# A change to a kernel

A Trainium2 kernel in Tile. Each change is traced through the code before it is run; then its result is given, and at the end why.

## The inputs

From the reference program:

~~~python
D_MODEL = 1024
BATCH = 1
SEQ = 256
DEPTH = 2
N_MIXERS = 4
RMS_EPS = 1e-6
LN_EPS = 1e-5
NEG_INF = -1e30
BIG = 1e9
D_FF = -(-8 * D_MODEL // (3 * 256)) * 256
CONV_WIDTH = 31
NSA_HEAD_DIM = 64
NSA_HEADS = D_MODEL // NSA_HEAD_DIM
NSA_KV_GROUPS = 4
NSA_CMP_BLOCK = 32
NSA_CMP_STRIDE = 16
NSA_SLC_BLOCK = 64
NSA_TOP_N = 16
NSA_LOCAL_BLOCKS = 2
NSA_WINDOW = 512
NSA_Q_CHUNK = 32
NSA_PROJ = NSA_HEADS * NSA_HEAD_DIM + 6 * NSA_KV_GROUPS * NSA_HEAD_DIM + 3 * NSA_HEADS
ROPE_THETA = 500000.0
ROPE_DIMS = NSA_HEAD_DIM // 4
S5_GROUP = 16
S5_STATE = 64
S5_N_GROUPS = D_MODEL // S5_GROUP
POOL_WINDOWS = (2, 4, 8, 16)
POOL_GROUP = D_MODEL // len(POOL_WINDOWS)
N_A_LAYERS = DEPTH // 2
N_B_LAYERS = DEPTH - N_A_LAYERS
N_META = 16
EPS = 1e-6
NEG_INF_2 = -1e30
D_FF_2 = 2816
GLA_HEADS = 4
GLA_DK = D_MODEL // 2 // GLA_HEADS
GLA_DV = D_MODEL // GLA_HEADS
GLA_QK = GLA_HEADS * GLA_DK
GLA_V = GLA_HEADS * GLA_DV
GLA_RANK = 16
GLA_TAU = 16.0
CHUNK = 64
N_Q_HEADS = 16
def setup_inputs(seed=0):
    out = dict(first_inputs(seed))
    for name, value in second_inputs(seed + 1).items():
        if name != "x":
            out[name + "_2"] = value
    return out
def setup_inputs(seed=0):
    import zlib
    import numpy as np
    out = dict(_drawn_inputs(seed))
    spreads = {}
    factors = {'nsa_q_gain': 8.0,
     'nsa_k_gain': 8.0,
     'nsa_cmp_pos': 6.304,
     'nsa_cmp_b1': 5.514,
     'gla_norm_2': 14.813,
     'kv_norm_2': 14.544,
     'swa_sinks_2': 48.154}
    for name, (base, spread) in spreads.items():
        noise = np.random.default_rng([zlib.crc32(name.encode()), seed]).standard_normal(out[name].shape)
        drawn = base * np.exp(spread * noise) if base else spread * noise
        out[name] = __import__('jax').numpy.asarray(drawn.astype(out[name].dtype))
    for name, factor in factors.items():
        out[name] = (out[name] * factor).astype(out[name].dtype)
    return out
~~~

## The kernel

This version passes the check below. Parts that the changes do not touch are left out, as marked.

~~~python
import math
from contextlib import ExitStack, contextmanager, nullcontext
import numpy as np
import concourse.bacc as _bacc
import concourse.bass as bass
import concourse.tile as tile
from concourse import mybir
F32 = mybir.dt.float32
F32R = mybir.dt.float32r
BF16 = mybir.dt.bfloat16
I32 = mybir.dt.int32
AF = mybir.ActivationFunctionType
ALU = mybir.AluOpType
AX = mybir.AxisListType
PSUM = bass.MemoryType.PSUM
P = 128
D = 1024
KD = D // P
SEQ = 256
NM = 16
L2 = SEQ + NM
FF = 2816
MF = FF // P
UW = 2048
CW = 31
EPS = 1e-6
LN_EPS = 1e-5
NEG = -1e30
def fm_units(w, order=None):
    k, m = w.shape
    t = w.reshape(k // P, P, m // P, P)
    if order is not None:
        t = t[:, :, order]
    t = t.transpose(2, 0, 1, 3).reshape(-1, UW // P, P, P)
    return np.ascontiguousarray(t.transpose(0, 2, 1, 3).reshape(-1, P, UW))
def tm_units(w):
    k, m = w.shape
    t = w.reshape(k // 512, 4, P, m // 512, 512).transpose(3, 0, 2, 1, 4)
    return np.ascontiguousarray(t.reshape(-1, P, UW))
def out_units(w):
    w = w.reshape(2, 2, 4, 64, D).transpose(0, 2, 1, 3, 4).reshape(2, 512, D)
    return [fm_units(x) for x in w]
def pairs(n):
    return [i // 2 + (i % 2) * (n // 2) for i in range(n)]
def cols(v):
    v = np.asarray(v)
    return np.moveaxis(v.reshape(v.shape[:-1] + (v.shape[-1] // P, P)), -1, 0)
# ... lines 48 to 105 left out
def shape_consts():
# ... lines 107 to 135 left out
    o["rep"] = np.tile(np.eye(16, dtype=f), (1, 8))
    o["trig"] = np.ascontiguousarray(np.broadcast_to(tab, (P, 16)))
    return o
TAPS = {
    0: (("dve", 0, 16), ("pool", 16, 31)),
    1: (("dve", 0, 31),),
    2: (("pool", 0, 31),),
    3: (("dve", 0, 31),),
    4: (("dve", 0, 31),),
    5: (("pool", 0, 23), ("dve", 23, 31)),
    6: (("pe", 0, 31),),
    7: (("pe", 0, 12), ("dve", 12, 24), ("pool", 24, 31)),
}
BANKS = dict.fromkeys("abcd", 2)
COMMON = ("fg", "fs", "fu", "sq", "sqacc", "rv", "ry", "rq", "r", "rr", "rtok", "pv", "tl")
class Pre:
    def __init__(self, b, src, gi, T, cols=None):
        self.b, self.src, self.gi, self.T, self.cols = b, src, gi, T, cols
        self.hi, self.lo, self.acc, self.k = [], [], None, 0
    def feed(self):
        b, k, T = self.b, self.k, self.T
        nc = b.nc
        s = self.src[k]
        hi = b.t(b.gp, [P, L2], F32R, "ghi")[:, :T]
        lo = b.t(b.gp, [P, L2], F32R, "glo")[:, :T]
        g = b.gains[:, self.gi, k:k + 1]
        i = nc.scalar.activation(hi, s, AF.Copy, scale=g)
        self.last = i, nc.vector.scalar_tensor_tensor(lo, s, g, hi.bitcast(F32), op0=ALU.mult, op1=ALU.subtract)
        self.hi.append(hi)
        self.lo.append(lo)
        sq = b.small("sq", bufs=3)[:, :T]
        nc.scalar.activation(sq, s, AF.Square)
# ... lines 168 to 172 left out
            self.r = b.rsqrt(self.acc, T, b.eps)
        else:
            self.r = b.small("rtok", 4)[:, :len(self.cols)]
            b.pow_rsqrt(self.r, self.acc, len(self.cols), 1.0)
    def all(self):
        for _ in range(KD):
            self.feed()
        return self
class LazyJobs:
    def __init__(self, makers):
        self.makers, self.made = makers, {}
    def __len__(self):
        return len(self.makers)
    def __getitem__(self, i):
        if i not in self.made:
            self.made[i] = self.makers[i]()
        return self.made[i]
NSA_PLAN = (28, 10, 10, 12, 12, 12, 12, 16, 8, 12, 12, 4, 0, 0, 0, 0, 2, 4, 0, 9, 0, 9, 2, 0, 0, 2, 4, 4, 2)
NSA_EVENTS = (("w0", 2), ("w1", 2), ("kv2", 4), ("kv0", 7), ("c0", 9), ("c1", 9), ("c", 11), ("q1", 10), ("p01", 12),
              ("p00", 12), ("f01", 14), ("d01", 15), ("f00", 15), ("d00", 17), ("p11", 14), ("p10", 17), ("f11", 21),
              ("f10", 23), ("d11", 27), ("d10", 28))
SWA_PLAN = (24, 6, 8, 10, 0, 0, 0, 0, 0, 0, 10, 2, 8, 8, 12)
SWA_EVENTS = (("q1", 4), ("m11", 5), ("m10", 5), ("f01", 7), ("d01", 8), ("f00", 8), ("d00", 10), ("f11", 13), ("d11", 16),
              ("f10", 15), ("d10", 16))
GLA_PLAN = (25, 4, 12, 12, 12)
NBG = 4
SLAG = 3
NLAG = 3
BGA = 2
BGD = 4
BGPOOL = False
NP = 1
NDUM = 20
NWARM = 28
class B:
    def __init__(self, tc, nc, a, ctx):
        self.tc, self.nc, self.a = tc, nc, a
        pool = lambda **k: ctx.enter_context(tc.tile_pool(**k))
        self.cp = pool(name="const", bufs=1)
        self.wp = pool(name="w", bufs=3)
        self.hp = pool(name="h", bufs=1)
        self.gp = pool(name="g", bufs=KD)
        self.sp = pool(name="small", bufs=1)
        self.pp = pool(name="ps", bufs=1, space=PSUM)
        self.nu = 0
        self.cur = None
        self.n = 0
        self.fence = None
        self.pin = False
        self.ahead, self.slow = [], False
    def name(self, s):
        self.n += 1
        return f"{s}_{self.n}"
    def t(self, pool, shape, dt=F32, tag=None, **k):
        return pool.tile(shape, dt, tag=tag, name=self.name(tag), **k)
    def small(self, tag, n=L2, dt=F32, **k):
        return self.t(self.sp if tag in COMMON else self.ph, [P, n], dt, tag, **k)
    def big(self, *shape, tag="big", dt=F32, parts=P):
        return self.t(self.bp, [P] + list(shape), dt, tag, bufs=self.nbig[tag])[:parts]
    @contextmanager
    def phase(self, name, psum, **nbig):
        with ExitStack() as ctx:
            pool = lambda **k: ctx.enter_context(self.tc.tile_pool(reuse_waits="tile", **k))
            self.nps, self.nbig = psum, nbig
            self.nth = {}
            self.bp = pool(name=name + "_big", bufs=1)
            self.ph = pool(name=name + "_ph", bufs=2)
            yield
    def ps(self, use="pm"):
        n = self.nth.get(use, 0)
        self.nth[use] = n + 1
        groups = self.nps[use]
        tag = groups[n % len(groups)]
        return self.t(self.pp, [P, 512], F32, "ps" + tag, bufs=BANKS[tag])
    def after(self, i):
        return nullcontext() if i is None else self.tc.issue_after(i.ins)
    def pe(self, fn, *a, **k):
        with self.after(self.pe_last if self.pin else None):
            i = fn(*a, **k)
        if self.pin:
            self.pe_last = i
        return i
    def mm(self, *a, **k):
        return self.pe(self.nc.tensor.matmul, *a, **k)
    @contextmanager
    def pinned(self):
        self.pin, self.pe_last = True, None
        yield
        self.pin = self.slow = False
    def consts(self):
        nc = self.nc
        c = self.cp
        self.h = []
        self.gains = self.t(c, [P, 17, KD], tag="gains")
        nc.scalar.dma_start(self.gains, self.a["gains"])
        for i, q in enumerate((nc.sync, nc.scalar)):
            h = self.t(self.hp, [P, 4, L2], tag=f"h{i}")
            q.dma_start(h, self.a["hT"][:, i])
            self.h += [h[:, k] for k in range(4)]
        self.eps = self.t(c, [P, 1], tag="eps")
        nc.gpsimd.memset(self.eps, EPS)
        self.table(self.eps)
        self.idle = self.t(c, [P, 2 * P], BF16, "idle")
        nc.gpsimd.memset(self.idle, 0.0)
        self.keep_clock(NWARM)
        self.convc = self.small("convc", 36 * KD, bufs=1)
        self.ident = self.t(c, [P, P], tag="ident")
        self.mean = self.t(c, [P, P], tag="mean")
        nc.gpsimd.memset(self.mean, 1.0 / D)
        self.lneps = self.t(c, [P, 1], tag="lneps")
        nc.gpsimd.memset(self.lneps, LN_EPS)
        self.mcol = self.t(c, [P, 1], tag="mcol")
        nc.gpsimd.memset(self.mcol, 1.0 / D)
        self.mhalf = self.t(c, [P, 16], tag="mhalf")
        nc.gpsimd.memset(self.mhalf, -0.5)
# ... lines 288 to 304 left out
        nc.gpsimd.tensor_copy(self.identb, self.ident)
        self.attmask = self.t(c, [P, 272], I32, "attmask")
        nc.sync.dma_start(self.attmask, self.a["attmask"])
        self.meandv = self.t(c, [P, P], tag="meandv")
        nc.gpsimd.memset(self.meandv, 1.0 / 256)
        self.reset = self.t(c, [P, L2], tag="reset")
        nc.gpsimd.memset(self.reset, 1.0)
        for i in (0, 16, 80, 144, 208):
            nc.gpsimd.memset(self.reset[:, i:i + 1], 0.0)
    def fetch(self, cols=UW, src=None):
        nc = self.nc
        order = ()
        if self.fence is not None:
            self.fence[0] -= 1
            if self.fence[0] < 0:
                order = self.fence[1]
                self.fence = None
        raw = self.t(self.wp, [P, cols], F32, "raw")
        hi = self.t(self.wp, [P, cols], F32R, "whi")
        lo = self.t(self.wp, [P, cols], F32R, "wlo")
        if src is None:
            src = self.a["wall"][self.nu]
            self.nu += 1
        nc.sync.dma_start(raw, src)
        eng = nc.gpsimd if self.slow and BGPOOL else nc.vector
        def piece(i, n, wide):
            def f(*after):
                with ExitStack() as ctx:
                    for x in after + tuple(order):
                        ctx.enter_context(self.after(x))
                    q = slice(i * n, (i + 1) * n)
                    if wide:
                        nc.scalar.activation(hi[:, q], raw[:, q], AF.Copy)
                    else:
                        eng.tensor_sub(lo[:, q], raw[:, q], hi[:, q].bitcast(F32))
            return f
        work = []
        if self.slow:
            na = cols // BGA
            nd = cols // BGD
            for i in range(BGA):
                work += [piece(i, na, True)] + [piece(j, nd, False) for j in range(i * BGD // BGA, (i + 1) * BGD // BGA)]
        else:
            for i in range(2):
                work += [piece(i, cols // 2, True), piece(2 * i, cols // 4, False), piece(2 * i + 1, cols // 4, False)]
        return hi, lo, work
    def unit(self, *what):
        u = self.ahead.pop(0) if self.ahead else self.fetch(*what)
        while u[2]:
            u[2].pop(0)()
        if self.pin:
            while len(self.ahead) < 2:
                self.ahead.append(self.fetch())
                if not self.slow:
                    self.background(6)
        return u[:2]
    def background(self, n, *after):
        for u in self.ahead:
            while u[2] and n:
                u[2].pop(0)(*after)
                n -= 1
    def raw(self, pieces):
        raw = self.t(self.wp, [P, UW], F32, "raw")
        w = UW // pieces
        for i in range(pieces):
            self.nc.sync.dma_start(raw[:, i * w:(i + 1) * w], self.a["wall"][self.nu][:, i * w:(i + 1) * w])
        self.nu += 1
        return raw
    def wtile(self):
        if self.cur is None or self.cur[2] == UW // P:
            hi, lo = self.unit()
            self.cur = [hi, lo, 0]
        i = self.cur[2]
        self.cur[2] += 1
        return self.cur[0][:, i * P:(i + 1) * P], self.cur[1][:, i * P:(i + 1) * P]
    def linear(self, nm, nk, T, xhi, xlo, evac):
        nc = self.nc
        for m in range(nm):
            ps = self.ps()
            for k in range(nk):
                hi, lo = self.wtile()
                nc.tensor.matmul(ps[:, :T], lhsT=hi, rhs=xhi[k], start=(k == 0), stop=False)
                nc.tensor.matmul(ps[:, :T], lhsT=hi, rhs=xlo[k], start=False, stop=False)
                nc.tensor.matmul(ps[:, :T], lhsT=lo, rhs=xhi[k], start=False, stop=(k == nk - 1))
            evac(m, ps[:, :T])
    def split(self, hi, lo, src):
        i = self.nc.scalar.activation(hi, src, AF.Copy)
        return i, self.nc.vector.tensor_sub(lo, src, hi.bitcast(F32))
    def acc_mean(self, acc, s, k, T, cols=None):
        nc = self.nc
# ... lines 395 to 400 left out
        if cols is not None:
            ps = self.ps("aux")[:, :len(cols)]
            for i, c in enumerate(cols):
                nc.tensor.matmul(ps[:, i:i + 1], lhsT=acc[:, c:c + P], rhs=self.mcol, start=True, stop=False)
                nc.tensor.matmul(ps[:, i:i + 1], lhsT=s[:, c:c + P], rhs=self.mcol, start=False, stop=True)
            return ps
        ps = self.ps("aux")[:, :T]
        nc.tensor.matmul(ps, lhsT=self.mean, rhs=acc, start=True, stop=False)
        self.last_mean = nc.tensor.matmul(ps, lhsT=self.mean, rhs=s, start=False, stop=True)
        return ps
    def keep_clock(self, n, after=None):
        ps = self.ps("aux")
        with self.after(after):
            for i in range(n):
                self.nc.tensor.matmul(ps[:, :2 * P], lhsT=self.idle[:, :P], rhs=self.idle, start=(i == 0), stop=(i == n - 1))
    def table(self, after, fn=AF.Abs_reciprocal_sqrt):
        t = self.small("tl", 1)
        return self.nc.scalar.activation(t, after[:, :1], fn)
    def rsqrt(self, ps, T, eps, tag="r", half=1.0):
        nc = self.nc
        y = self.small("ry")[:, :T]
        nc.scalar.activation(y, ps, AF.Abs_reciprocal_sqrt, bias=eps, scale=1.0)
# ... lines 423 to 428 left out
        r = self.small(tag)[:, :T]
        nc.vector.scalar_tensor_tensor(r, q, 1.5 * half, y, op0=ALU.add, op1=ALU.mult)
        return r
    def pow_rsqrt(self, out, src, n, scale):
        nc = self.nc
        v = self.small("pv", 16)[:, :n]
        nc.vector.tensor_scalar(v, src, scale, EPS, op0=ALU.mult, op1=ALU.add)
        nc.gpsimd.tensor_tensor(out=out, in0=v, in1=self.mhalf[:, :n], op=ALU.pow)
    def residual(self, src, T, pre):
        nc = self.nc
        def done(m, ps):
            nc.vector.tensor_add(src[m], src[m], ps)
            pre.feed()
        return done
    def postnorm(self, src, gi, T, half, then):
        nc = self.nc
        st = {"acc": None, "y": []}
        def done(m, ps, part=None):
# ... lines 447 to 454 left out
            nc.scalar.activation(sq, ps, AF.Square)
            nc.vector.tensor_scalar(y, ps, self.gains[:, gi, m:m + 1], None, op0=ALU.mult)
            if m == 0:
                self.table(y)
# ... lines 459 to 464 left out
            for k in range(KD):
# ... lines 466 to 468 left out
                i = then(k)
                if k == 3 and i is not None:
                    self.fence = [2, i]
        return done
    def ffn(self, pre, done):
        nc = self.nc
        T = pre.T
# ... lines 476 to 479 left out
        def evac(m, ps):
# ... lines 481 to 491 left out
            nc.vector.tensor_mul(u, ps, st["s"])
            hi, lo = big[0][:, i % 4, :T], big[1][:, i % 4, :T]
            self.split(hi, lo, u)
            hhi.append(hi)
            hlo.append(lo)
        self.linear(2 * MF, KD, T, pre.hi, pre.lo, evac)
        self.linear(KD, MF, T, hhi, hlo, done)
    def conv(self, src, done):
        nc = self.nc
        T = SEQ
        H = CW - 1
# ... lines 503 to 513 left out
        for i, eng in enumerate((nc.gpsimd, nc.vector)):
# ... lines 515 to 522 left out
        ms = self.ps("aux")[:, :T]
# ... lines 524 to 530 left out
        def taps_dve(c, j0, j1, bias):
            u = us[c]
            acc = self.big(T, tag="cy")
            if bias:
                nc.vector.tensor_scalar(acc, u[:, j0:j0 + T], wd[:, c, j0:j0 + 1], cc[:, 2, c:c + 1],
                                        op0=ALU.mult, op1=ALU.add)
            else:
                nc.vector.tensor_scalar(acc, u[:, j0:j0 + T], wd[:, c, j0:j0 + 1], None, op0=ALU.mult)
            for j in range(j0 + 1, j1):
                nc.vector.scalar_tensor_tensor(acc, u[:, j:j + T], wd[:, c, j:j + 1], acc, op0=ALU.mult, op1=ALU.add)
            return acc
        def taps_pool(c, j0, j1, bias):
            u = us[c]
            acc = self.big(T, tag="cy")
            if bias:
                nc.scalar.activation(acc, u[:, j0:j0 + T], AF.Identity, bias=cc[:, 2, c:c + 1], scale=wd[:, c, j0:j0 + 1])
            else:
                nc.scalar.activation(acc, u[:, j0:j0 + T], AF.Copy, scale=wd[:, c, j0:j0 + 1])
            for j in range(j0 + 1, j1):
                pr = self.big(T, tag="pr")
                nc.scalar.activation(pr, u[:, j:j + T], AF.Copy, scale=wd[:, c, j:j + 1])
                nc.gpsimd.tensor_add(acc, acc, pr)
            return acc
        def taps_pe(c, j0, j1, bias):
            ps = self.ps("tap")[:, :T]
            for j in range(j0, j1):
                nc.tensor.matmul(ps, lhsT=diag[c, j], rhs=us[c][:, j:j + T], start=(j == j0), stop=(j == j1 - 1))
            o = self.big(T, tag="cy")
            if bias:
                nc.scalar.activation(o, ps, AF.Identity, bias=cc[:, 2, c:c + 1], scale=1.0)
            else:
                nc.vector.tensor_copy(o, ps)
            return o
# ... lines 564 to 566 left out
        def taps(c, engines):
            for i, (e, j0, j1) in enumerate(TAPS[c]):
                if e in engines:
                    parts[c, i] = fn[e](c, j0, j1, i == 0)
# ... lines 571 to 613 left out
        mu = self.ps("aux")[:, :T]
        for k in range(KD):
            nc.tensor.matmul(mu, lhsT=self.mean, rhs=y[k], start=(k == 0), stop=(k == KD - 1))
        var = self.ps("aux")[:, :T]
# ... lines 618 to 637 left out
    def trig_tables(self):
        nc = self.nc
        v = nc.vector
        MG = float(1.5 * 2 ** 23)
# ... lines 642 to 661 left out
        def frac(o, i):
            y = self.small("ty", 8 * 3 * n, bufs=1)[:, :i.shape[1]]
            v.tensor_scalar(y, i, MG, None, op0=ALU.add)
            v.tensor_scalar(y, y, -MG, None, op0=ALU.add)
            v.tensor_sub(o, i, y)
# ... lines 667 to 669 left out
        two = self.small("ttwo", 2 * n, bufs=1)
# ... lines 671 to 675 left out
        nc.scalar.activation(cs, two, AF.Sin, scale=2.0 * math.pi)
# ... lines 677 to 683 left out
        self.rope = [out[:, tb] for tb in range(2)]
    def apply_rope(self, eng, x, nh, tab):
        a = self.small("ra", 128)[:, :nh * 16].rearrange("p (h d) -> p h d", d=16)
        b = self.small("rb", 128)[:, :nh * 16].rearrange("p (h d) -> p h d", d=16)
        bc = lambda i, lo, n: tab[:, i:i + 1, lo:lo + n].to_broadcast([P, nh, n])
        eng.tensor_mul(a, x[:, :, :16], bc(0, 0, 16))
        eng.tensor_mul(b[:, :, :8], x[:, :, 8:16], bc(1, 0, 8))
        eng.tensor_mul(b[:, :, 8:], x[:, :, :8], bc(1, 8, 8))
        eng.tensor_add(x[:, :, :16], a, b)
    def tm_chunk(self, cols, xhi, xlo, evac):
        ps = [self.ps() for _ in cols]
# ... lines 695 to 705 left out
    def fm_chunk(self, nm, nk, T, xhi, xlo, evac):
        for m in range(nm):
            ps = self.ps()[:, :T]
            for k in range(nk):
                whi, wlo = self.wtile()
                for n, (w, x) in enumerate(((whi, xhi[k]), (whi, xlo[k]), (wlo, xhi[k]))):
                    self.mm(ps, lhsT=w, rhs=x, start=(k + n == 0), stop=(k - nk + n == 1))
                    if k - nk + n == 1:
                        evac(m, ps)
                    yield
    def out_chunk(self, x, T, done):
        return self.fm_chunk(KD, 4, T, *[[t[:, k, :T] for k in range(4)] for t in x], done)
    def fill(self, n):
        while n > 0 and self.chunks:
            name, chunk, price = self.chunks[0]
            if next(chunk, self) is self:
                self.chunks.pop(0)
            else:
                n -= price
    def need(self, name):
        while any(c[0] == name for c in self.chunks):
            self.fill(0.1)
        for f in self.left.pop(name, ()):
            f()
    def leave(self, name, f):
        self.left.setdefault(name, []).append(f)
    def head_norm(self, x, nh, gain):
        nc = self.nc
        sq = self.small("hsq", 512, bufs=1)[:, :nh * 64].rearrange("p (h d) -> p h d", d=64)
        nc.scalar.activation(sq, x, AF.Square)
        ss = self.small("hss", 16)[:, :nh]
        nc.vector.tensor_reduce(ss, sq, axis=AX.X, op=ALU.add)
        f = self.small("hf", 16)[:, :nh]
        self.pow_rsqrt(f, ss, nh, 1.0 / 64)
        nc.vector.tensor_mul(x, x, f.unsqueeze(2).to_broadcast([P, nh, 64]))
        nc.vector.tensor_mul(x, x, gain[:, None, :].to_broadcast([P, nh, 64]))
    def transposes(self, ins, evac, width=P, use="tp"):
        nc = self.nc
        ps = self.ps(use)
        for i, s in enumerate(ins):
            n = s.shape[0]
            f = 1
            for d in s.shape[1:]:
                f *= d
            self.pe(nc.tensor.transpose, ps[:f, i * width:i * width + n], s, self.ident[:n, :n])
        evac(ps)
    def q_block(self, name, ps, scale, gain, tab, dst, f=None):
# ... lines 753 to 788 left out
        def turn(j, s):
            p = ps_.pop((j, s))
            pT = pTs[j, s] = self.big(2, 2 * P, tag="pT")
            def evac(t):
                t = t.rearrange("p (f t) -> p f t", f=2)
                if s:
                    nc.scalar.activation(pT, t, AF.Copy)
                else:
                    nc.vector.tensor_copy(pT, t)
            self.transposes([p[:, i, f * P:(f + 1) * P] if jobs[j][1] else p[:, 2 * f + i]
                             for f in range(2) for i in range(2)], evac)
        def outputs(j):
            half, tb, i0, q, k, v, masks, softmax, last = jobs[j]
            first = (half, tb) not in out
            if first:
                out[half, tb] = self.ps("o").rearrange("p (j t) -> p j t", j=4)
            o = out[half, tb]
            for f in range(2):
                js = slice(i0, i0 + 2) if tb else slice(2 * f, 2 * f + 2)
                for s in range(2):
                    self.mm(o[64 * s:64 * s + 64, js].rearrange("p j t -> p (j t)"), lhsT=v(f if tb else 0, 2 * half + s),
                            rhs=pTs[j, s][:, f], start=(first and f == 0), stop=False)
            if last:
                finish((half, tb), o)
        self.slow = True
# ... lines 814 to 832 left out
        self.slow = False
    @staticmethod
    def units():
        return ((1, 0), (1, 2), (0, 0))
    def normalise(self, p, rc, pool):
        if pool >= NP:
            self.nc.gpsimd.tensor_mul(p, p, rc.unsqueeze(2).to_broadcast(list(p.shape)))
            return
        for i in range(p.shape[1]):
            self.nc.vector.tensor_scalar(p[:, i], p[:, i], rc[:, i:i + 1], None, op0=ALU.mult)
    def few_T(self, p):
        pT = self.small("cpT", P)
        self.transposes([p.rearrange("p h n -> p (h n)")], lambda t: self.nc.scalar.activation(pT, t[:, :P], AF.Copy))
        return pT
    def few_keys(self, o, pT, v):
        for j in range(4):
            self.mm(o[:, j], lhsT=v[:, j], rhs=pT, start=False, stop=(j == 3))
    def few_values(self, v, src):
        self.nc.vector.tensor_mul(v, src, self.headmask.unsqueeze(2).to_broadcast([P, 8, 64]))
    def heads_done(self, o, st, half, tb):
        if tb:
            st[half] = [self.big(4, SEQ, tag="kT", dt=F32R) for _ in range(2)]
        hi, lo = [t[:, :, tb * P:(tb + 1) * P] for t in st[half]]
        self.split(hi, lo, o)
    def nsa(self, pre, done):
        nc = self.nc
        cols = (P, 0)
        T = pre.T
        G = 4
# ... lines 862 to 898 left out
                def put(c, copy):
                    def f(t):
                        t = t.rearrange("p (g t) -> p g t", g=G)
                        n = P - 16 * tb
                        copy(kT[0, c][:64, :, tb * P:tb * P + n], t[:64, :, :n])
                        n = 16 - 16 * tb
                        copy(kT[0, c][64:, :, tb * P - 16 + n:tb * P + P - 16], t[64:, :, n:])
                    return f
# ... lines 907 to 911 left out
        def proj_q(half):
            def evac(i, ps):
                tb = 1 - i
                qf[half, tb] = [self.small("qf", 8, bufs=8) for _ in range(2)]
                self.q_block(f"q{half}", ps, rt[:, tb:tb + 1], gain(0), self.rope[tb],
                             qT[half][:, :, tb * P:(tb + 1) * P], qf[half, tb])
            yield from self.tm_chunk(cols, pre.hi, pre.lo, evac)
# ... lines 919 to 934 left out
            def evac(t):
                for tb in range(2):
                    gt = gate[tb] = self.small("gate", 48)
                    nc.vector.tensor_scalar(gt, t[:, 48 * tb:48 * tb + 48], nrt[:, tb:tb + 1], 80.0, op0=ALU.mult, op1=ALU.min)
                    nc.scalar.activation(gt, gt, AF.Exp)
                    nc.vector.tensor_scalar(gt, gt, 1.0, None, op0=ALU.add)
                    nc.vector.reciprocal(gt, gt)
            self.leave("gates", lambda: self.transposes([raw[:, c:c + P] for c in (0, P)], evac, width=48, use="misc"))
        cmpd = {}
        def compress_1(c):
            w1 = cmpd["w1", c] = self.big(16, 64, tag="w1")
            nc.sync.dma_start(w1.rearrange("p a b -> p (a b)"), self.a["nsa_w1"][:, 1024 * c:1024 * c + 1024])
# ... lines 947 to 986 left out
        def cmp_probs(half, tb):
# ... lines 988 to 1002 left out
            sm = self.small("cm", 8)
            nc.vector.tensor_reduce(sm, s, axis=AX.X, op=ALU.add)
            nc.vector.reciprocal(sm, sm)
            nc.vector.tensor_mul(sm, sm, gate[tb][:, 8 * half:8 * half + 8])
# ... lines 1007 to 1009 left out
        def few(half, tb):
            cmpd[half, tb] = self.few_T(cmpd[half, tb])
        def softmax(b, half, tb):
            def f(ps, p, hs, pool):
                n = p.shape[1]
                up, down = qf[half, tb]
                m = self.small("am", 4, bufs=6)[:, :n]
                nc.vector.tensor_reduce(m, ps, axis=AX.X, op=ALU.max)
                i0 = nc.vector.tensor_mul(m, m, down[:, hs])
                rc = self.small("arc", 4, bufs=4)[:, :n]
                for i in range(n):
                    i1 = nc.scalar.activation(p[:, i], ps[:, i], AF.Exp, bias=m[:, i:i + 1],
                                              scale=up[:, hs.start + i:hs.start + i + 1], accum_out=rc[:, i:i + 1])
                def post():
                    nc.vector.reciprocal(rc, rc)
                    nc.vector.tensor_mul(rc, rc, gate[tb][:, 16 * b + 8 * half:16 * b + 8 * half + 8][:, hs])
                    self.normalise(p, rc, pool)
                return i0, i1, post
            return f
        def job(half, b, u):
            tb, i0 = u
            return (half, tb, i0, qT[half], kT[b][:, half], lambda kb, g: va[b][:, kb, g],
                    [None] * tb + [self.masks[:, :P]], softmax(b, half, tb), b == 2 and i0 == 2 * tb)
        st = {}
        banks = {}
        def finish(half, tb):
            o = banks.pop((half, tb))
            self.few_keys(o, cmpd[half, tb], cmpd["v"][:, half])
            self.heads_done(o, st, half, tb)
            if (half, tb) == (0, 0):
                self.chunks.append(("out", self.out_chunk(st[0], T, lambda m, ps: nc.vector.tensor_add(
                    pre.src[m], pre.src[m], ps)), 0.5))
# ... lines 1042 to 1070 left out
    def gla(self, pre, done):
        nc = self.nc
        H = 4
        T = pre.T
        xhi, xlo = pre.hi, pre.lo
        r = pre.r
        bg, gh = self.gla_c[:, :4], self.gla_c[:, 4:6]
# ... lines 1078 to 1080 left out
        E = [self.big(H, L2) for _ in range(3)]
        dd = self.big(H, L2)
        dec = self.small("dec", H * 5, bufs=1).rearrange("p (h c) -> p h c", h=H)
        ls = self.big(H, L2)
        lr = self.small("lr", bufs=1)[:16, :T]
        def r_evac(m, ps):
            nc.vector.tensor_mul(sr[m // 4][:, m % 4], ps, r)
        def start():
            ws = [self.unit(KD * P, self.a["gla_lr"]), self.unit()]
            ps = [self.ps("gx")[:, :T] for _ in range(3)]
            for k in range(KD):
                for i in range(3):
                    j = k if i < 2 else KD + k
                    whi, wlo = [w[:, j * P:j * P + P] for w in ws[i > 0]]
                    for n, (w, x) in enumerate(((whi, xhi[k]), (whi, xlo[k]), (wlo, xhi[k]))):
                        self.mm(ps[i], lhsT=w, rhs=x, start=(k + n == 0), stop=(k + n == KD + 1))
            nc.vector.tensor_mul(lr, ps[0][:16], r[:16])
            for m in range(2):
                r_evac(m, ps[1 + m])
        def gates():
            for h in range(H):
                ps = self.ps("gx")[:, :T]
                self.mm(ps, lhsT=self.gla_wg[:, h * P:h * P + P], rhs=lr, start=True, stop=True)
                nc.scalar.activation(ls[:, h], ps, AF.Abs, bias=bg[:, h:h + 1], scale=1.0)
                nc.vector.tensor_scalar(bc[:, h], ps, bg[:, h:h + 1], 0.0, op0=ALU.add, op1=ALU.min)
            for h in range(H):
                nc.scalar.activation(ls[:, h], ls[:, h], AF.Exp, scale=-1.0)
                nc.scalar.activation(ls[:, h], ls[:, h], AF.Ln, bias=1.0, scale=1.0)
                nc.vector.tensor_sub(ls[:, h], bc[:, h], ls[:, h])
                nc.vector.tensor_tensor_scan(bc[:, h], self.reset[:, :T], ls[:, h], 0.0, op0=ALU.mult, op1=ALU.add)
                nc.gpsimd.tensor_sub(dd[:, h, :16], bc[:, h, 15:16].to_broadcast([P, 16]), bc[:, h, :16])
                b3 = bc[:, h, 16:].rearrange("p (c t) -> p c t", t=64)
                nc.gpsimd.tensor_sub(dd[:, h, 16:].rearrange("p (c t) -> p c t", t=64),
                                     b3[:, :, 63:64].to_broadcast([P, 4, 64]), b3)
                for i, (s_, sc) in enumerate(((bc, 1 / 16), (bc, -1 / 16), (dd, 1 / 16))):
                    last = nc.scalar.activation(E[i][:, h], s_[:, h], AF.Exp, scale=sc)
                nc.gpsimd.tensor_copy(dec[:, h, :1], E[0][:, h, 15:16])
                nc.gpsimd.tensor_copy(dec[:, h, 1:], E[0][:, h, 16:].rearrange("p (c t) -> p c t", t=64)[:, :, 63])
                for i in range(3):
                    nc.gpsimd.tensor_mul(E[i][:, h], E[i][:, h], r)
            return last
        sts = [{} for _ in range(H)]
        def project(h):
            st = sts[h]
            def evac(m, ps):
                if m == 0:
                    st["ke"] = self.small("gke")
                    nc.vector.tensor_mul(st["ke"], ps, E[2][:, h])
                    st["k"] = self.small("gk")
                    nc.vector.tensor_mul(st["k"], ps, E[1][:, h])
                elif m == 1:
                    st["q"] = self.small("gq")
                    nc.vector.scalar_tensor_tensor(st["q"], ps, float(128 ** -0.5), E[0][:, h], op0=ALU.mult, op1=ALU.mult)
                else:
                    v = st[f"v{m - 2}"] = self.small(f"gv{m - 2}")
                    nc.vector.tensor_mul(v, ps, r)
            return self.fm_chunk(4, KD, T, xhi, xlo, evac)
        def turn(h):
            st = sts[h]
            vt = st["vt"] = self.small("gvt", 512).rearrange("p (b j d) -> p b j d", b=2, j=2)
            kt = st["kt"] = self.small("gkt", 256).rearrange("p (b d) -> p b d", b=2)
            mt = st["mt"] = self.small("gmt", 384, bufs=1)[:16].rearrange("p (j d) -> p j d", j=3)
            ps = self.ps("gx").rearrange("p (b j d) -> p b j d", b=2, j=2)
            pk = self.ps("gx")[:, :256].rearrange("p (b d) -> p b d", b=2)
            pm = self.ps("gx")[:16, :384].rearrange("p (j d) -> p j d", j=3)
            for j, x in ((2, st["ke"]), (0, st["v0"]), (1, st["v1"])):
                for b, c in enumerate(blocks):
                    self.pe(nc.tensor.transpose, ps[:, b, j] if j < 2 else pk[:, b], x[:, c:c + P], self.ident)
                self.pe(nc.tensor.transpose, pm[:, j], x[:, :16], self.ident)
            nc.scalar.activation(kt, pk, AF.Copy)
            nc.scalar.activation(vt, ps, AF.Copy)
            nc.vector.tensor_copy(mt, pm)
        def inside(h):
            st = sts[h]
            q, k = st["q"], st["k"]
            pa = self.ps("gx")[:, :272]
            for b, c in enumerate(blocks):
                self.mm(pa[:, b * P:(b + 1) * P], lhsT=k[:, c:c + P], rhs=q[:, c:c + P], start=True, stop=True)
            self.mm(pa[:16, 256:], lhsT=k[:, :16], rhs=q[:, :16], start=True, stop=True)
            at = st["at"] = self.small("gat")
            nc.gpsimd.memset(at, 0.0)
            nc.vector.copy_predicated(at[:, :256], self.attmask[:, :256], pa[:, :256])
            nc.vector.copy_predicated(at[:16, 256:], self.attmask[:16, 256:], pa[:16, 256:])
        def states(h):
            st = sts[h]
            kt, vt, mt = st["kt"], st["vt"], st["mt"]
            S = st["S"] = []
            for n, (b, p0) in enumerate(((None, 0), (0, 0), (0, 64), (1, 0))):
                if n % 2 == 0:
                    both = self.ps("gx").rearrange("p (i d) -> p i d", i=2)
                pkv = both[:, n % 2]
                if n == 0:
                    self.mm(pkv, lhsT=mt[:, 2], rhs=mt[:, :2].rearrange("p j d -> p (j d)"), start=True, stop=True)
                else:
                    self.mm(pkv, lhsT=kt[p0:p0 + 64, b], rhs=vt[p0:p0 + 64, b].rearrange("p j d -> p (j d)"),
                            start=True, stop=True)
                s = self.small("gS", 256, bufs=5)
                if n == 0:
                    nc.vector.tensor_copy(s, pkv)
                else:
                    nc.vector.scalar_tensor_tensor(s, S[-1], dec[:, h, n:n + 1], pkv, op0=ALU.mult, op1=ALU.add)
                S.append(s)
        def outputs(h):
            st = sts[h]
            q, vt, mt, at, S = [st[n] for n in ("q", "vt", "mt", "at", "S")]
            st["po"], st["sq"] = [], []
            for j in range(2):
                o = self.ps("gx")[:, :T]
                self.mm(o[:, :16], lhsT=mt[:, j], rhs=at[:16, 256:], start=True, stop=True)
                for b, c in enumerate(blocks):
                    self.mm(o[:, c:c + P], lhsT=vt[:, b, j], rhs=at[:, b * P:(b + 1) * P], start=True, stop=False)
                    for i in range(2):
                        cc = c + 64 * i
                        self.mm(o[:, cc:cc + 64], lhsT=S[2 * b + i][:, j * P:(j + 1) * P],
                                rhs=q[:, cc:cc + 64], start=False, stop=(i == 1))
                sq = self.small("sq", bufs=3)[:, :T]
                nc.scalar.activation(sq, o, AF.Square)
                st["po"].append(o)
                st["sq"].append(sq)
        ob = []
        def normed(h):
            st = sts[h]
            ms = self.ps("aux")[:, :T]
            for j in range(2):
                self.mm(ms, lhsT=self.meandv, rhs=st["sq"][j], start=(j == 0), stop=(j == 1))
            rr = self.rsqrt(ms, T, self.eps, tag="rr")
            if h % 2 == 0:
                ob.append([self.big(4, L2, dt=F32R) for _ in range(2)])
            for j in range(2):
                i = 2 * (h % 2) + j
                u = self.small("go", bufs=4)[:, :T]
                nc.vector.scalar_tensor_tensor(u, st["po"][j], gh[:, j:j + 1], rr, op0=ALU.mult, op1=ALU.mult)
                nc.vector.tensor_mul(u, u, sr[h // 2][:, i])
                self.split(ob[-1][0][:, i], ob[-1][1][:, i], u)
        part = [self.big(4, L2, tag="y") for _ in range(2)]
        self.left = {}
        with self.pinned():
            start()
            self.chunks = [("r", self.fm_chunk(6, KD, T, xhi, xlo, lambda m, ps: r_evac(m + 2, ps)), 0.53)]
            self.chunks += [(f"p{h}", project(h), 0.53) for h in range(H)]
            with self.after(self.last_rsqrt):
                nc.scalar.preload_act_table_set("natural_log_exp_and_others")
            self.fill(GLA_PLAN[0])
            last = gates()
            self.need("r")
            with self.after(last):
                for t in sr:
                    nc.scalar.activation(t, t, AF.Silu)
            for h in range(H):
                self.need(f"p{h}")
                if h == 3:
                    self.chunks.append(("out", self.out_chunk(ob[0], T, lambda m, ps: nc.scalar.activation(
                        part[m // 4][:, m % 4], ps, AF.Copy)), 0.53))
                self.fill(GLA_PLAN[1])
                turn(h)
                inside(h)
                self.fill(GLA_PLAN[2])
                states(h)
                self.fill(GLA_PLAN[3])
                outputs(h)
                self.fill(GLA_PLAN[4])
                normed(h)
            self.need("out")
        for _ in self.out_chunk(ob[1], T, lambda m, ps: done(m, ps, part[m // 4][:, m % 4])):
            pass
    def shared_kv(self, pre):
        nc = self.nc
        G = 4
        rt = pre.r
        rope = self.rope2.rearrange("p (b i d) -> p b i d", b=3, i=2)
        kT = self.t(self.kvp, [P, 2, 2, P], tag="skT")
        kM = self.t(self.kvp, [P, 2, 2, 16], tag="skM")
        v = self.t(self.kvp, [P, 2, G, 64], tag="sv")
# ... lines 1254 to 1258 left out
        def evac(i, ps):
# ... lines 1260 to 1266 left out
            def put(t):
                t = t[:, :2 * n].rearrange("p (g n) -> p g n", g=2)
                if i < 2:
                    nc.vector.tensor_copy(kT[:, :, i], t)
                    return
                for s in range(2):
                    pr = slice(64 * s, 64 * s + 64)
                    nc.vector.tensor_copy(kM[pr, :, s], t[pr])
            self.leave("k", lambda: self.transposes(
                [k[:n, 2 * g:2 * g + 2].rearrange("p h d -> p (h d)") for g in range(2)], put, width=n, use="misc"))
        for _ in self.tm_chunk(pre.cols, pre.hi, pre.lo, evac):
            pass
        self.chunks = []
        self.need("k")
        pr = self.ps("misc")[:, :256]
        nc.tensor.matmul(pr, lhsT=self.rep, rhs=vm.rearrange("p g d -> p (g d)"), start=True, stop=True)
        for half in range(2):
            for j in range(4):
# ... lines 1285 to 1287 left out
    def swa(self, pre, done):
        nc = self.nc
        cols = (P, 0)
        T = pre.T
# ... lines 1292 to 1297 left out
        def meta_scores(half, tb):
            ps = self.ps("misc")[:, :128].rearrange("p (j s n) -> p s j n", s=2, n=16)
            for j in range(4):
                self.mm(ps[:, :, j], lhsT=qT[half][:, j, tb * P:(tb + 1) * P], rhs=kM[:, half], start=True, stop=True)
            s = self.small("ms", 128, bufs=4).rearrange("p (h n) -> p h n", n=16)
            for g in range(2):
                nc.vector.tensor_scalar(s[:, 4 * g:4 * g + 4], ps[:, g], 0.125, None, op0=ALU.mult)
            m = self.small("mm", 8, bufs=4)
            nc.vector.tensor_reduce(m, s, axis=AX.X, op=ALU.max)
            nc.vector.tensor_max(m, m, self.sinks[:, 8 * half:8 * half + 8])
            nc.gpsimd.tensor_scalar(m, m, -1.0, None, op0=ALU.mult)
            sm[half, tb] = s, m
            pm[half, tb] = self.small("pm", 128, bufs=4).rearrange("p (h n) -> p h n", n=16)
        def softmax(half, tb):
            def f(ps, p, hs, pool):
                s, mm = sm[half, tb]
                n = p.shape[1]
                m = self.small("am", 4, bufs=6)[:, :n]
                nc.vector.tensor_reduce(m, ps, axis=AX.X, op=ALU.max)
                nm = self.small("anm", 4, bufs=6)[:, :n]
                i0 = nc.vector.scalar_tensor_tensor(nm, m, -0.125, mm[:, hs], op0=ALU.mult, op1=ALU.min)
                rc = self.small("arc", 4, bufs=4)[:, :n]
                for i in range(n):
                    nc.scalar.activation(p[:, i], ps[:, i], AF.Exp, bias=nm[:, i:i + 1], scale=0.125,
                                         accum_out=rc[:, i:i + 1])
                e = self.small("cs", 68, bufs=4)[:, :n * 17].rearrange("p (h n) -> p h n", n=17)
                nc.gpsimd.tensor_add(e[:, :, :16], s[:, hs], nm.unsqueeze(2).to_broadcast([P, n, 16]))
                nc.gpsimd.tensor_add(e[:, :, 16], self.sinks[:, 8 * half:8 * half + 8][:, hs], nm)
                i1 = nc.scalar.activation(e, e, AF.Exp)
                def post():
                    es = self.small("aes", 4, bufs=4)[:, :n]
                    nc.vector.tensor_reduce(es, e, axis=AX.X, op=ALU.add)
                    nc.vector.tensor_add(rc, rc, es)
                    nc.vector.reciprocal(rc, rc)
                    self.normalise(p, rc, pool)
                    nc.gpsimd.tensor_mul(pm[half, tb][:, hs], e[:, :, :16], rc.unsqueeze(2).to_broadcast([P, n, 16]))
                return i0, i1, post
            return f
        def job(half, u):
            tb, i0 = u
            return (half, tb, i0, qT[half], kT[:, half].rearrange("p b t -> p (b t)"), lambda kb, g: v[:, kb, g],
                    [self.masks[:, P:]] * tb + [self.masks[:, :P]], softmax(half, tb), i0 == 2 * tb)
        banks = {}
        def finish(half, tb):
            o = banks.pop((half, tb))
            self.few_keys(o, pm[half, tb], vM[:, half])
            self.heads_done(o, st, half, tb)
            if (half, tb) == (0, 0):
                self.chunks.append(("out", self.out_chunk(st[0], T, lambda m, ps: nc.scalar.activation(
                    part[m // 4][:, m % 4], ps, AF.Copy)), 0.5))
        def proj_q(half):
            def evac(i, ps):
                tb = 1 - i
                self.q_block(f"q{half}", ps, rt[:, tb:tb + 1], None, rope[:, tb], qT[half][:, :, tb * P:(tb + 1) * P])
            yield from self.tm_chunk(cols, pre.hi, pre.lo, evac)
        self.left = {}
        self.chunks = [("q0", proj_q(0), 1), ("q1", proj_q(1), 1)]
# ... lines 1355 to 1374 left out
    def all(self, ctx):
        nc = self.nc
        lin = dict(pm="aabbcc", aux="d")
        att = dict(pm="b", tp="c", sc="a", o="d", aux="d", misc="c")
        with self.phase("conv", dict(pm="aabb", tap="c", aux="d"), u=8, cy=11, pr=4, dg=41, chi=8, clo=8):
            self.consts()
            src = [h[:, NM:] for h in self.h]
# ... lines 1382 to 1403 left out
        self.kvp = ctx.enter_context(self.tc.tile_pool(name="skv", bufs=1, reuse_waits="tile"))
# ... lines 1405 to 1413 left out
        def finish(k):
            (nc.sync if k % 2 else nc.scalar).dma_start(self.a["out"][k], src[k])
        with self.phase("m1b", lin, big=12, y=2):
            self.ffn(p10, self.postnorm(src, 15, SEQ, 0.5, finish))
def build(tc, nc, a):
    with ExitStack() as ctx:
        B(tc, nc, a, ctx).all(ctx)
def kernel(**inputs):
    from concourse.bass_utils import run_bass_kernel_spmd
    arrays = layout({k: np.asarray(v) for k, v in inputs.items()})
    nc = _bacc.Bacc("TRN2", target_bir_lowering=False, num_devices=1)
    a = {n: nc.dram_tensor(n, v.shape, mybir.dt.from_np(v.dtype), kind="ExternalInput").ap() for n, v in arrays.items()}
    a["out"] = nc.dram_tensor("out", (KD, P, SEQ), F32, kind="ExternalOutput").ap()
    with tile.TileContext(nc, schedule_with_timeline_sim=True) as tc:
        build(tc, nc, a)
    r = run_bass_kernel_spmd(nc, [arrays], core_ids=[0])
    out = np.asarray(r.results[0]["out"]).reshape(D, SEQ)
    return np.ascontiguousarray(out.T)[None]
~~~

## The check

Each version is built for the chip and then run in the instruction-level simulator with its race detector on. The run must end, and the outputs must be finite and agree with the reference within bounds. A version can fail by a data race, a semaphore race, a deadlock, NaN or inf, wrong values, a read of memory that it has not written, or a refusal by the build. The simulator fills memory that was never written with NaN and refuses most reads of bytes that still belong to an earlier tile. Tile gives a tile its slot at its first write; tiles of one tag take their slots in the order in which the code first writes them, while other ready work may be reordered; a deadlock over slots is found when the kernel is built.

## Change 1, to the kernel above

~~~diff
--- before.py
+++ after.py
@@ -194,13 +194,14 @@
 SWA_PLAN = (24, 6, 8, 10, 0, 0, 0, 0, 0, 0, 10, 2, 8, 8, 12)
 SWA_EVENTS = (("q1", 4), ("m11", 5), ("m10", 5), ("f01", 7), ("d01", 8), ("f00", 8), ("d00", 10), ("f11", 13), ("d11", 16),
               ("f10", 15), ("d10", 16))
-GLA_PLAN = (25, 4, 12, 12, 12)
+GLA_PLAN = (29, 4, 11, 10, 4)
 NBG = 4
 SLAG = 3
 NLAG = 3
 BGA = 2
 BGD = 4
-BGPOOL = False
+GLA_POOL = 0
+GLA_POOL0 = 3
 NP = 1
 NDUM = 20
 NWARM = 28
@@ -219,7 +220,7 @@
         self.n = 0
         self.fence = None
         self.pin = False
-        self.ahead, self.slow = [], False
+        self.ahead, self.slow, self.pool = [], False, 0
     def name(self, s):
         self.n += 1
         return f"{s}_{self.n}"
@@ -259,6 +260,7 @@
         self.pin, self.pe_last = True, None
         yield
         self.pin = self.slow = False
+        self.pool = 0
     def consts(self):
         nc = self.nc
         c = self.cp
@@ -326,7 +328,7 @@
             src = self.a["wall"][self.nu]
             self.nu += 1
         nc.sync.dma_start(raw, src)
-        eng = nc.gpsimd if self.slow and BGPOOL else nc.vector
+        pool = self.pool
         def piece(i, n, wide):
             def f(*after):
                 with ExitStack() as ctx:
@@ -336,7 +338,7 @@
                     if wide:
                         nc.scalar.activation(hi[:, q], raw[:, q], AF.Copy)
                     else:
-                        eng.tensor_sub(lo[:, q], raw[:, q], hi[:, q].bitcast(F32))
+                        (nc.gpsimd if i < pool else nc.vector).tensor_sub(lo[:, q], raw[:, q], hi[:, q].bitcast(F32))
             return f
         work = []
         if self.slow:
@@ -1165,20 +1167,22 @@
             st = sts[h]
             kt, vt, mt = st["kt"], st["vt"], st["mt"]
             S = st["S"] = []
+            pkv = []
             for n, (b, p0) in enumerate(((None, 0), (0, 0), (0, 64), (1, 0))):
-                if n % 2 == 0:
-                    both = self.ps("gx").rearrange("p (i d) -> p i d", i=2)
-                pkv = both[:, n % 2]
+                if n != 1:
+                    bank = self.ps("aux" if n == 3 else "gx").rearrange("p (i d) -> p i d", i=2)
+                pkv.append(bank[:, n % 2])
                 if n == 0:
-                    self.mm(pkv, lhsT=mt[:, 2], rhs=mt[:, :2].rearrange("p j d -> p (j d)"), start=True, stop=True)
+                    self.mm(pkv[n], lhsT=mt[:, 2], rhs=mt[:, :2].rearrange("p j d -> p (j d)"), start=True, stop=True)
                 else:
-                    self.mm(pkv, lhsT=kt[p0:p0 + 64, b], rhs=vt[p0:p0 + 64, b].rearrange("p j d -> p (j d)"),
+                    self.mm(pkv[n], lhsT=kt[p0:p0 + 64, b], rhs=vt[p0:p0 + 64, b].rearrange("p j d -> p (j d)"),
                             start=True, stop=True)
+            for n in range(4):
                 s = self.small("gS", 256, bufs=5)
                 if n == 0:
-                    nc.vector.tensor_copy(s, pkv)
+                    nc.vector.tensor_copy(s, pkv[n])
                 else:
-                    nc.vector.scalar_tensor_tensor(s, S[-1], dec[:, h, n:n + 1], pkv, op0=ALU.mult, op1=ALU.add)
+                    nc.vector.scalar_tensor_tensor(s, S[-1], dec[:, h, n:n + 1], pkv[n], op0=ALU.mult, op1=ALU.add)
                 S.append(s)
         def outputs(h):
             st = sts[h]
@@ -1215,6 +1219,7 @@
         part = [self.big(4, L2, tag="y") for _ in range(2)]
         self.left = {}
         with self.pinned():
+            self.pool = GLA_POOL0
             start()
             self.chunks = [("r", self.fm_chunk(6, KD, T, xhi, xlo, lambda m, ps: r_evac(m + 2, ps)), 0.53)]
             self.chunks += [(f"p{h}", project(h), 0.53) for h in range(H)]
@@ -1226,6 +1231,7 @@
             with self.after(last):
                 for t in sr:
                     nc.scalar.activation(t, t, AF.Silu)
+            self.pool = GLA_POOL
             for h in range(H):
                 self.need(f"p{h}")
                 if h == 3:
~~~

### Trace

1. The hunks in order.
- `GLA_PLAN` goes from (25, 4, 12, 12, 12) to (29, 4, 11, 10, 4): the number of background matmuls that `fill` issues between the GLA stages.
- `BGPOOL` is removed; `GLA_POOL = 0` and `GLA_POOL0 = 3` are added.
- `__init__` sets `self.pool = 0`; `pinned` resets it on exit.
- `fetch` captures `pool = self.pool`; the `lo` pieces with `i < pool` go to GpSimd. Buffers: tags `raw`, `whi`, `wlo` of pool `w` (bufs=3).
- `states` issues all four matmuls, then all four VectorE reads. PSUM tiles: n=0,1 share a `gx` tile, n=2 takes a `gx` tile, n=3 an `aux` tile.
- `gla` sets `self.pool` to 3 before `start()` and to 0 before the head loop.

2. GpSimd pieces. `self.slow` is set only around `attend`, so in GLA the work list is `piece(i, cols // 2, True), piece(2*i, cols // 4, False), piece(2*i+1, cols // 4, False)`. With cols = 2048 the narrow pieces are 0..3 of 512 columns; pieces 0, 1, 2 go to GpSimd, piece 3 to VectorE. For the `gla_lr` unit cols = 1024 and pieces are 256 wide.
Are the operands legal? `raw`, `hi` and `lo` all come from `self.wp`, an SBUF pool, so the ban on GpSimd touching PSUM is respected. Both inputs are F32 (`hi[:, q].bitcast(F32)`), start at partition 0 and have equal shape. The output is an F32R tile. Whether GpSimd may write float32r, the Trainium skill does not say. The old line `eng = nc.gpsimd if self.slow and BGPOOL` was never taken with `BGPOOL = False`, so this operand pairing is new and remains a risk of refusal.

3. Who writes what piece 0 reads? `raw` is written by `nc.sync.dma_start(raw, src)`; `hi[:, 0:1024]` by wide piece 0, traced before narrow pieces 0 (columns 0:512) and 1 (512:1024). Wide piece 1 writes 1024:2048 before narrow pieces 2 and 3. All four quarters of `lo` are written, three by GpSimd and one by VectorE, on disjoint columns. `unit` drains `u[2]` before it returns the tiles, so every matmul read is traced after the writes and Tile places the waits. Each GpSimd core reads and writes only its own partitions here.

4. Can the GpSimd queue form a cycle? Its neighbours in `gla` are the `tensor_sub`, `tensor_copy` and `tensor_mul` lines in `gates`, and `memset(at, 0.0)`. A GpSimd `lo` piece needs a free `wlo` slot. `unit` keeps the current unit plus two ahead, which is 3 tiles for bufs=3. A new fetch is traced inside `unit` after every matmul of the previous unit has been traced, so the slot it waits for is released by earlier-traced matmuls that need nothing later. In `start` both `ws` units are live: the first `unit` pops or fetches one and fills `ahead` to two, the second pops one and fetches another. That pattern of allocation is untouched by the diff; only the engine of three pieces differs. Units fetched under `pool = 3` keep their captured value after `self.pool = GLA_POOL`, which changes the engine and not the bytes.

5. `states` by hand.
- n=0: new `gx` tile A, `pkv[0] = A[:, 0]`, columns 0:256.
- n=1: no new tile, `pkv[1] = A[:, 1]`, columns 256:512, operands from partitions 0:64.
- n=2: new `gx` tile B, `pkv[2] = B[:, 0]`, operands from partitions 64:128.
- n=3: new `aux` tile C, `pkv[3] = C[:, 1]`, operands from partitions 0:64.
Each read region of 128 × 256 fp32 is written in full by its own matmul (lhsT free size 128, rhs free size 256). The unwritten halves B[:, 1] and C[:, 0] are never read.

6. Written-bits. All four matmuls carry `start=True, stop=True`. The n=1 matmul clears the bits of bank A after n=0 wrote it. The Trainium skill, page "PSUM — Partial Sum Buffer", states that this flag clears bits and leaves data, which stays readable by VectorE. Nothing accumulates onto A[:, 0], so `tensor_copy(s, pkv[0])` gets the right values.

7. Row tiles in one bank. The same page warns that TensorE writes from different row tiles into one bank collide. Previously n=2 (rows 64:128) and n=3 (rows 0:64) shared a bank with a VectorE read between them. With the reads moved behind all matmuls that separation is gone, and the diff gives n=2 and n=3 separate tiles B and C, both live until the second loop, so in different banks. n=1 (rows 0:64) and n=2 (rows 64:128) are in A and B. In bank A, n=0 uses rows 0:16 and n=1 rows 0:64, now back to back with no read between them. Both start at row 0, so they occupy the same row position with overlapping rows, and the tensor engine page of the Trainium skill ("TensorE: Matmul & The Clock Gate") has matmuls start and end in program order. Their tile sizes differ.

8. PSUM slots. A, B and C may be live together: n=3 is traced before any read, though the reads of A depend only on n=0 and n=1. `turn` already writes three `gx` tiles before reading any, and `start` does too, so the `gx` groups offer at least three banks or release them by independent reads. The GLA phase map is left out of `all`. Taking `aux` as "d" with `BANKS` 2: other `aux` users are `ms` in `normed(h-1)`, read by `rsqrt` before `states(h)` is traced. If `gx` also rotates through "d", A's release still needs only the reads for n=0, 1, which need matmuls 0 and 1 only; B's needs S[1] and matmul 2. Every wait points to earlier matmuls, and no cycle with the pinned TensorE order appears.

9. Shifted rotation. `gx` calls per head: 3 + 1 + 2 + 2 = 8, the same as before. `aux` calls per head rise from 1 to 2. In `outputs`, the two `o` tiles stay live until `normed`, which takes `ms` from `aux`; C is released by the n=3 read before that. `gS` has bufs=5: four tiles per head, read by `outputs(h)` before `states(h+1)`.

10. The plan. `need(f"p{h}")` and `need("out")` drain whatever `fill` left, so each chunk completes in order. Does run-ahead exceed the two slots of `gq`, `gk`, `gke`, `gv`? One projection is 4 × 8 × 3 = 96 yields at 0.53, about 51 units. Per head `fill` spends 4 + 11 + 10 + 4 = 29, below 51, so only head h+1 is in flight beside head h: two tiles per tag. `fill(29)` covers about 55 of the 144 yields of chunk "r". The "out" chunk at h = 3 reads `ob[0]`, completed by `normed(1)`.

11. Weighing. No certain fault was found. The open risks are a build refusal of the GpSimd write to F32R `lo`, and a bank conflict between n=0 and n=1 in tile A. The riskiest new access is the n=2/n=3 pair of row tiles, closed by `bank = self.ps("aux" if n == 3 else "gx")`. The version is forecast to pass.

Verdict before the run: it passes the check (chance of passing: 72 in 100).

### Result

The version passed the check.

## Why change 1 passed

A near version failed with a data race:

~~~text
PsumBankConflict: PSUM bank conflict (core 0): PE WRITE(psa_1645_10784) and the earlier PE WRITE(psa_1645_10784) both use PSUM bank 3, partitions 0-31, and nothing orders them: the earlier instruction is PE instruction #6509 and engine PE is only synchronized with PE instructions through #6482. PSUM collision: two Tensor Engine matmuls from different row tiles (stationary operands at SBUF partitions 64 and 0, tiling mode 64x128) write the same PSUM bank quadrant (partitions 0-127 and 0-127) without ordering. The PE array runs different row tiles of one tiling mode concurrently; on trn2 this is NRT error 1004 (PSUM_COLLISION) at 4 or more fp32 columns per matmul and silently wrong sums at 1-2 [cut]
~~~

From that version to this one:

~~~diff
--- before.py
+++ after.py
@@ -1170,7 +1170,7 @@
             pkv = []
             for n, (b, p0) in enumerate(((None, 0), (0, 0), (0, 64), (1, 0))):
-                if n % 2 == 0:
-                    both = self.ps("gx").rearrange("p (i d) -> p i d", i=2)
-                pkv.append(both[:, n % 2])
+                if n != 1:
+                    bank = self.ps("aux" if n == 3 else "gx").rearrange("p (i d) -> p i d", i=2)
+                pkv.append(bank[:, n % 2])
                 if n == 0:
                     self.mm(pkv[n], lhsT=mt[:, 2], rhs=mt[:, :2].rearrange("p j d -> p (j d)"), start=True, stop=True)
~~~

The weak place was `states`. The change moves all four VectorE reads behind all four matmuls. In the kernel before the change n=2 (`kt[64:128]`) and n=3 (`kt[0:64]`) shared the tile `both`, but the `scalar_tensor_tensor` read of n=2's half was traced between them. Tile orders two engines on one bank, so matmul n=3 waited for that read, which waited for matmul n=2.

The near version moved the reads and kept `if n % 2 == 0: both = self.ps("gx")`. Its message names one tile twice, `psa_1645_10784`, with stationary operands at partitions 64 and 0 in mode 64x128: these fit n=2 and n=3, the only pair in `states` with those rows in one tile and the only pair that the repair parts.

The rule comes from the Trainium skill, page "PSUM — Partial Sum Buffer", and the message agrees: TensorE writes from different row tiles of one tiling mode into one bank × quadrant collide, with error 1004 from 4 fp32 columns; these write 256.

`if n != 1: bank = self.ps("aux" if n == 3 else "gx")` gives n=2 and n=3 a tile each. Only n=0 and n=1 still share a bank, and both start at partition 0. That pair and the GpSimd write to F32R `lo` were accepted by build and simulator; on the chip they are not run.

The trace in hindsight. Step 7 decided it: it saw that the separating read was gone and that n=2 and n=3 got separate tiles.

Step 4 is false for `start`: "after every matmul of the previous unit has been traced". There the second `self.unit()` fetches again before any matmul is traced: two live units plus two ahead, four tiles per tag against bufs=3, not "3 tiles". The step closed this only on the pattern being unchanged.

Step 1 is false where it calls the `GLA_PLAN` entries numbers of matmuls: `fill` spends them as a budget at 0.53 a yield, so `fill(29)` issues about 55 matmuls, as step 10 counts.

Step 8 guessed `aux` as "d" and inferred the `gx` banks; the GLA phase map is left out.

The result settles, for build and simulator only, the GpSimd F32R write, the n=0/n=1 pair and the PSUM slots.

To carry over. When reads of PSUM are moved from between matmuls to after them, list the matmuls that now write one bank × quadrant back to back and compare the start partitions of their stationary operands; different row tiles of one tiling mode there need a PSUM tile each, or a wait or an explicit drain between them.
